# A change to a kernel

A Trainium2 kernel in raw Bass. Each change is traced through the code before it is run; then its result is given, and at the end why.

## The inputs

From the reference program:

~~~python
D_MODEL = 1024
BATCH = 1
SEQ = 256
DEPTH = 1
GRID_W = 64
CTX_LEN = 256
N_HEADS = 6
QK_NOPE_DIM = 128
QK_ROPE_DIM = 64
V_HEAD_DIM = 128
Q_LORA_RANK = 384
KV_LORA_RANK = 256
MLA_WIDTH = N_HEADS * V_HEAD_DIM
FOURIER_GROUPS = 4
FOURIER_GROUP_DIM = 64
FOURIER_WIDTH = FOURIER_GROUPS * FOURIER_GROUP_DIM
MIX_WIDTH = MLA_WIDTH + FOURIER_WIDTH
IN_PROJ_WIDTH = FOURIER_WIDTH + Q_LORA_RANK + KV_LORA_RANK + QK_ROPE_DIM
ROPE_BASE = 10000.0
Q_BLOCK = 128
N_EXPERTS = 32
TOP_K = 4
D_FF = 1024
SWIGLU_LIMIT = 7.0
SWIGLU_ALPHA = 1.702
EXPERT_BLOCK = 128
RMS_EPS = 1e-6
N_MOD = 6
D_A = D_MODEL // 2
GMLP_GROUPS = 4
GMLP_CHUNK = 128
D_B = D_MODEL // 2
CONV_WIDTH = 31
HEAD_DIM = 64
N_HEADS_2 = D_MODEL // 128
D_C = N_HEADS_2 * HEAD_DIM
MOBA_BLOCK = 256
MOBA_TOPK = 3
Q_CHUNK = 128
N_BRANCH = 3
D_BRANCH = 512
W_IN_COLS = 3 * D_A + 3 * D_B + 4 * D_C + N_BRANCH * D_MODEL
ALPHA = (2 * DEPTH) ** 0.25
BETA = (8 * DEPTH) ** -0.25
LN_EPS = 1e-5
DEPTH_3 = 2
N_MOD_3 = 9
def setup_inputs(seed=0):
    out = dict(first_inputs(seed))
    for name, value in second_inputs(seed + 1).items():
        if name != "x":
            out[name + "_2"] = value
    for name, value in third_inputs(seed + 2).items():
        if name != "x":
            out[name + "_3"] = value
    return out
def setup_inputs(seed=0):
    import zlib
    import numpy as np
    out = dict(_drawn_inputs(seed))
    spreads = {}
    factors = {'norm_ffn_post': 2.742,
     'norm_q_lat': 6.343,
     'b_gate': 8.0,
     'b_up': 8.0,
     'b_down': 8.0,
     'mod_b_3': 5.453,
     'norm_g_3': 3.539,
     'pool_scale_3': 6.277,
     'diff_lambda_3': 8.0,
     'diff_subln_g_3': 7.573}
    for name, (base, spread) in spreads.items():
        noise = np.random.default_rng([zlib.crc32(name.encode()), seed]).standard_normal(out[name].shape)
        drawn = base * np.exp(spread * noise) if base else spread * noise
        out[name] = jnp.asarray(drawn.astype(out[name].dtype))
    for name, factor in factors.items():
        out[name] = (out[name] * factor).astype(out[name].dtype)
    return out
~~~

## The kernel

This version passes the check below. Parts that the changes do not touch are left out, as marked.

~~~python
from contextlib import ExitStack, contextmanager
import concourse.bass as bass
import numpy as np
from concourse import mybir
F32 = mybir.dt.float32
F32R = mybir.dt.float32r
I32 = mybir.dt.int32
ALU = mybir.AluOpType
ACT = mybir.ActivationFunctionType
AX = mybir.AxisListType.X
P = 128
D = 1024
SEQ = 256
TT = SEQ // P
KT = D // P
RMS_EPS = 1e-6
LN_EPS = 1e-5
PIECE = 1024
H_MLA, NOPE, ROPE, VDIM = 6, 128, 64, 128
# ... lines 20 to 22 left out
E, TOPK, DFF = 32, 4, 1024
LIMIT, SWISH = 7.0, 1.702
SLOTS = 64
ITEMS = E + SEQ * TOPK // SLOTS
ROWS = 4
W2, D_A, CONV, H2, DH2 = 8192, 512, 31, 8, 64
ALPHA = 2.0 ** 0.25
LAYERS, DFF3, MODS3 = 2, 2816, 9
# ... lines 31 to 33 left out
TABLES = {"ident": 128, "cos1": 256, "sin1": 256, "turn1": 64, "dft_c": 512, "dft_s": 512, "group_c": 128,
          "group_s": 128, "upper": 128, "dist": 512, "count": 1024, "cos3": 256, "sin3": 256, "turn3": 128,
          "slot": 128, "fold": 64, "item": 64}
# ... lines 37 to 43 left out
class Signal:
    def __init__(self, nc, name, unit=1):
        self.sem, self.unit = nc.alloc_semaphore(name=name), unit
        self.sent, self.seen, self.turn, self.base = 0, {}, 0, 0
    def up(self):
        self.sent += self.unit
        return self.sem, self.unit
    def own(self, back=0):
        return self.sem, self.turn + (self.sent - back * self.unit)
    def next(self, eng, n=1):
        who = eng.engine
        self.seen[who] = self.seen.get(who, self.base) + n * self.unit
# ... lines 56 to 61 stand in the diff
def turns(eng, count, *per_turn):
    with eng.Fori(0, count) as i:
        before = [(s.sent, s.seen.get(eng.engine, s.base)) for s, _ in per_turn]
        for s, n in per_turn:
            s.turn = i * (n * s.unit)
        yield i
        for (s, n), (sent, seen) in zip(per_turn, before):
            s.turn = 0
            dsent, dseen = s.sent - sent, s.seen.get(eng.engine, s.base) - seen
            assert dsent in (0, n * s.unit) and dseen in (0, n * s.unit) and dsent + dseen, (s.sem, dsent, dseen)
            if dsent:
                s.sent += (count - 1) * n * s.unit
            if dseen:
                s.seen[eng.engine] += (count - 1) * n * s.unit
class Core:
    def __init__(self, ctx, nc, ins, out):
        self.nc, self.ins, self.out, self.ctx = nc, ins, out, ctx
        self.bank = [ctx.enter_context(nc.psum_tensor(f"bank{b}", [P, 512], F32)) for b in range(8)]
        self.filled = [Signal(nc, f"filled{b}") for b in range(8)]
        self.emptied = [Signal(nc, f"emptied{b}") for b in range(8)]
        sb = lambda name, shape: ctx.enter_context(nc.sbuf_tensor(name, shape, F32))
        self.stage_signals = []
        self.x = sb("x", [P, TT, D])
        self.hT = sb("hT", [P, KT, SEQ])
        self.ident = sb("ident", [P, P])
        self.ones = sb("ones", [P, P])
        self.vec, n = {}, 0
# ... lines 89 to 94 left out
    def hold(self, name, shape):
        return self.ctx.enter_context(self.nc.sbuf_tensor(name, shape, F32, side="right"))
# ... lines 97 to 100 left out
    def first_w_in_2(self, sp):
        w_in = self.ins["w_in_2"].rearrange("(k p) n -> p k n", p=P)
        for s in range(2):
            sp.dma_start(self.ring[:, s, :].rearrange("p (k n) -> p k n", k=KT), w_in[:, :, s * 512:(s + 1) * 512])\
                .then_inc(*self.slot_in[s].up())
    def column(self, name, at=0, n=1):
        a = self.vec[name] + at
        return self.cols[:, a:a + n]
    def claim(self, pe, b):
        if self.filled[b].sent:
            pe.wait_ge(self.emptied[b].sem, self.filled[b].turn + self.filled[b].sent)
    def read(self, eng, b):
        return self.emptied[b].sem, self.filled[b].turn + self.filled[b].seen[eng.engine]
# ... lines 114 to 116 left out
class Stage:
    def __init__(self, core, name):
        self.core, self.nc, self.name, self.ctx = core, core.nc, name, ExitStack()
    def __enter__(self):
        self.ctx.__enter__()
        for signal in self.core.filled + self.core.emptied:
            signal.base, signal.seen = signal.sent, {}
        return self
    def __exit__(self, *a):
        return self.ctx.__exit__(*a)
    def sb(self, name, shape, dtype=F32):
        return self.ctx.enter_context(self.nc.sbuf_tensor(f"{self.name}_{name}", shape, dtype))
    def sem(self, name, unit=1):
        signal = Signal(self.nc, f"{self.name}_{name}", unit)
        self.core.stage_signals.append(signal)
        return signal
    def landed(self, name):
        return self.sem(name, 16)
    def block(self):
        return self.ctx.enter_context(self.nc.Block())
class Constants:
    def __init__(self, core, st):
        self.core, self.nc, self.ins = core, core.nc, core.ins
        self.tiles = []
        for group in VECTORS:
            total, first = sum(r for _, r in group), core.vec[group[0][0]]
# ... lines 143 to 156 left out
        for tile, landed, rows, _, group, a in self.tiles:
# ... lines 158 to 168 left out
    def scalar(self, act):
        nc, core = self.nc, self.core
        act.wait_ge(*self.c_in.next(act, len(CONDITIONS)))
        act.wait_ge(*self.zeroed.next(act))
        for k in range(2):
            nc.scalar.activation(core.cpad[:, :, k], self.craw[:, k, :], ACT.Silu).then_inc(*self.conditioned.up())
        nc.scalar.activation(core.cact[:], self.craw[:, 2, :], ACT.Silu)
    def tensor(self, pe):
        nc, core = self.nc, self.core
        for n, (tile, landed, rows, _, group, _) in enumerate(self.tiles):
            b = 5 + n % 3
            pe.wait_ge(*landed.next(pe, len(group)))
            core.claim(pe, b)
            nc.tensor.transpose(core.bank[b][:, 0:rows], tile[0:rows, :], core.ident[0:rows, 0:rows])\
                .then_inc(*core.filled[b].up())
    def vector(self, dve):
        nc, core = self.nc, self.core
        for n, (_, _, rows, first, _, _) in enumerate(self.tiles):
            b = 5 + n % 3
            dve.wait_ge(*core.filled[b].next(dve))
            nc.vector.tensor_copy(core.cols[:, first:first + rows], core.bank[b][:, 0:rows])\
                .then_inc(*core.emptied[b].up())
def add_rows(dve, signal, c, src, dst, first=True, before=(None, None), bias=None):
    vec, half, done = dve, PIECE // 2, list(before)
# ... lines 193 to 206 left out
class SideSums:
    def __init__(self, st, w, first, n_pieces, acc, n_turns, slot=None, bias=None):
        self.st, self.rows, self.acc, self.first = st, KT // 2, acc, first
        self.per_turn = n_pieces // n_turns
        self.n_pieces, self.before, self.n_turns = n_pieces, n_pieces % n_turns, n_turns
        assert self.before >= 1
        self.w = w.rearrange("(p j) n -> p j n", j=KT)
        self.slot = slot or [st.sb(f"side_w{s}", [P, self.rows, PIECE]) for s in range(2)]
        self.w_in = [st.landed(f"side_in{s}") for s in range(2)]
        self.w_used = [st.sem(f"side_used{s}") for s in range(2)]
        self.step = st.sem("side_step")
# ... lines 218 to 223 left out
    def gpsimd(self, pool):
        def load(s, cols):
            self.st.nc.gpsimd.dma_start(self.slot[s][:], self.w[:, s * self.rows:(s + 1) * self.rows, cols])\
                .then_inc(*self.w_in[s].up())
# ... lines 228 to 254 left out
    def vector(self, dve):
        for n in range(self.before):
            self.piece(dve, n)
# ... lines 258 to 260 left out
class Norm:
    def __init__(self, st, x, hT, scale=None, shift=None, tag="", normalise=False, xn=None):
        self.st, self.x, self.hT, self.scale, self.shift = st, x, hT, scale, shift
# ... lines 264 to 283 left out
        core = self.st.core
# ... lines 285 to 296 left out
        nc, core = self.st.nc, self.st.core
# ... lines 298 to 320 left out
        nc, core = self.st.nc, self.st.core
# ... lines 322 to 332 left out
def rms_residual(st, act, dve, banks, row, y, junk, small, sig):
    nc, core = st.nc, st.core
    taken, mean, root, inv, step = sig
    if act is not None:
        for t in range(TT):
            for n in range(2 if banks else 0):
# ... lines 339 to 342 left out
                act.wait_ge(*core.read(act, b))
# ... lines 344 to 359 left out
def mla(core):
    nc, ins = core.nc, core.ins
    tab = ins["tables"]
    with Stage(core, "mla") as st:
# ... lines 364 to 402 left out
        with Stage(core, "mla_norm") as s0:
# ... lines 404 to 434 left out
            def _(pool):
                prep.gpsimd(pool)
                nc.gpsimd.memset(wf[:], 0.0)
                nc.gpsimd.memset(brows[:], 0.0).then_inc(*zeroed.up())
            def modulated(eng, first, run):
                eng.wait_ge(*columns.next(eng, 3))
                eng.wait_ge(*core.emptied[5].ahead(len(prep.tiles) // 3 + 1))
# ... lines 442 to 445 left out
            def _(act):
# ... lines 447 to 453 left out
                for b in (2, 3):
                    act.wait_ge(*core.emptied[b].ahead(2))
# ... lines 456 to 458 left out
            def _(dve):
# ... lines 460 to 464 left out
                for b in (0, 1):
                    dve.wait_ge(*core.emptied[b].ahead(2))
# ... lines 467 to 497 left out
        with Stage(core, "mla_heads") as s1:
# ... lines 499 to 523 left out
            step = s1.sem("step")
            post = [s1.sem(f"post_{n}") for n in ("taken", "mean", "root", "inv", "step")]
            SC = float(NOPE + ROPE) ** -0.5
# ... lines 527 to 855 left out
            def _(act):
# ... lines 857 to 897 left out
                def exponents(h):
                    for t in range(TT):
                        b, i = 3 + 2 * (h % 2) + t, h * TT + t
                        act.wait_ge(*top.next(act))
                        nc.scalar.activation(prob[h % 2][:, t, :], bank[b][:], ACT.Exp, bias=soft[:, 1, i:i + 1],
                                             scale=SC, accum_out=soft[:, 2, i:i + 1])\
# ... lines 904 to 932 left out
        norm = Norm(st, core.x, core.hT, core.mod1[:, 5, :], core.mod1[:, 4, :])
# ... lines 934 to 936 left out
        rounds, ends, before = [st.sb(n, [P, E]) for n in ("rounds", "ends", "before")]
# ... lines 938 to 942 left out
        step, shifted, exped, gated, masked = [st.sem(n) for n in ("step", "shifted", "exped", "gated", "masked")]
        block = st.block()
        @block.sync
        def _(sp):
            sp.dma_start(wr[:], ins["w_router"].rearrange("(k p) n -> p k n", p=P)).then_inc(*w_in.up())
            sp.dma_start(br[:], ins["b_router"].partition_broadcast(P)).then_inc(*b_in.up())
            sp.dma_start(upper[:], ins["tables"][:, AT["upper"]:AT["upper"] + P]).then_inc(*b_in.up())
            sp.dma_start(item_no[:], ins["tables"][:, AT["item"]:AT["item"] + ITEMS + 1]).then_inc(*b_in.up())
            for m in range(3):
                weights.load(sp, 0, m)
# ... lines 953 to 977 left out
        def _(act):
            norm.scalar(act)
            for t in range(TT):
                act.wait_ge(*shifted.next(act))
                nc.scalar.activation(buf["expo"][:, t, :], buf["rank"][:, t, :], ACT.Exp).then_inc(*exped.up())
# ... lines 983 to 1046 left out
    def __init__(self, st):
        self.nc, self.ins, self.parts = st.nc, st.core.ins, KT // ROWS
        self.raw = [st.sb(f"raw{i}", [P, ROWS, D]) for i in range(3 * self.parts)]
        self.landed = [st.sem(f"landed{i}").sem for i in range(3 * self.parts)]
    def load(self, sp, which, m, free=None):
        which = which if not isinstance(which, int) else slice(which, which + 1)
        for q in range(self.parts):
            p = self.parts * m + q
            if free is not None:
                free(p)
            source = self.ins[("w_gate", "w_up", "w_down")[m]][which, ROWS * q * P:ROWS * (q + 1) * P, :]
            self.nc.sync.dma_start(self.raw[p][:], source.rearrange("o (p k) n -> p (o k) n", p=P))\
                .then_inc(self.landed[p], 16)
def experts_tiled(core, y, gatesT, info, first_slot, expert_of, weights_of, n_items, ends_of, weights):
    nc, ins = core.nc, core.ins
    PARTS, C, HALF = KT // ROWS, 512, 64
    PIECES = 3 * PARTS
    raw, landed = weights.raw, weights.landed
    with Stage(core, "tiled") as st:
# ... lines 1066 to 1068 left out
        xs, gate, up, sig, act_s = [st.sb(n, [P, KT * SLOTS]) for n in ("xs", "gate", "up", "sig", "act_s")]
# ... lines 1070 to 1078 left out
            def _(pool):
                nc.gpsimd.memset(zero[:], 0.0)
            @block.tensor
            def _(pe):
                for t in range(TT):
                    for n in range(2):
                        b = 4 + 2 * t + n
                        core.claim(pe, b)
                        for j in range(4):
                            last = nc.tensor.transpose(core.bank[b][:, j * P:(j + 1) * P],
                                                       core.hT[:, 4 * n + j, t * P:(t + 1) * P], core.ident[:])
                        last.then_inc(*core.filled[b].up())
            @block.scalar
            def _(act):
                for t in range(TT):
                    act.wait_ge(*core.filled[4 + 2 * t].next(act))
                    nc.scalar.activation(h_rows[:, t, 0:C], core.bank[4 + 2 * t][:], ACT.Copy)\
                        .then_inc(*core.emptied[4 + 2 * t].up())
            @block.vector
            def _(dve):
                for t in range(TT):
                    dve.wait_ge(*core.filled[5 + 2 * t].next(dve))
                    nc.vector.tensor_copy(h_rows[:, t, C:], core.bank[5 + 2 * t][:])\
                        .then_inc(*core.emptied[5 + 2 * t].up())
        LEAST = E
        items = nc.values_load(n_items[0:1, 0:1], min_val=LEAST, max_val=ITEMS)
        sem = lambda n: st.sem(n).sem
# ... lines 1106 to 1108 left out
        g_taken, u_taken, g_ready, sig_ready, act_ready = [sem(n) for n in (
            "g_taken", "u_taken", "g_ready", "sig_ready", "act_ready")]
# ... lines 1111 to 1113 left out
        start, own = sem("start"), sem("own")
        OWN = 9
        slots_in, bias_in = st.landed("slots_in"), st.landed("bias_in")
        block = st.block()
        G, U, Y, X = 4, 5, 6, 7
        turned = lambda b: core.bank[b][:].rearrange("p (j h s) -> p j h s", h=2, s=SLOTS)
        tiles = lambda a: a[:].rearrange("p (j h s) -> p j h s", h=2, s=SLOTS)
        def adjacent(j):
            first = j // ROWS * ROWS * P + j % ROWS
# ... lines 1123 to 1128 left out
        def expert_at(eng, e):
            at = weights_of[0:1, e:e + 1] if isinstance(e, int) else weights_of[0:1, bass.ds(e, 1)]
            return eng.value_load(at, min_val=0, max_val=E - 1)
        @block.sync
        def _(sp):
            sp.dma_start(slot_no[:], ins["tables"][:, AT["slot"]:AT["slot"] + 2 * SLOTS]).then_inc(*slots_in.up())
            sp.dma_start(bd[:], ins["b_down"]).then_inc(*bias_in.up())
            def ended(e):
                at = ends_of[0:1, e:e + 1] if isinstance(e, int) else ends_of[0:1, bass.ds(e, 1)]
                return sp.value_load(at, min_val=1, max_val=ITEMS)
            def load(e, m):
                last = ended(e - 1)
                which = slice(e, e + 1) if isinstance(e, int) else bass.ds(e, 1)
                weights.load(sp, which, m, lambda p: sp.wait_ge(used[p], last))
# ... lines 1143 to 1151 left out
        def _(pe):
# ... lines 1153 to 1171 left out
            def down(e):
                after(pe, act_ready, e + 1)
                product(expert_at(pe, e), 2, Y, lambda kt: tiles(act_s)[:, kt % 4, kt // 4, :])
# ... lines 1175 to 1259 left out
        def _(dve):
# ... lines 1261 to 1270 left out
            def owner(e, more=0):
                at = slice(e + more, e + more + 1) if isinstance(e, int) else bass.ds(e + more, 1)
# ... lines 1273 to 1277 left out
            def expert(e, first):
                mine, following = owner(e), owner(e, 1)
# ... lines 1280 to 1327 left out
def experts(core):
    nc, ins = core.nc, core.ins
    with Stage(core, "experts") as st:
# ... lines 1331 to 1337 left out
        weights = ExpertWeights(st)
        route(core, gatesT, info, first_slot, expert_of, weights_of, n_items, ends_of, weights)
        core.ring = core.hold("ring", [P, 2, 4096])
        core.slot_in = [Signal(nc, f"slot_in{s}", 16) for s in range(2)]
# ... lines 1342 to 1350 left out
            def _(sp):
                sp.dma_start(post[:], ins["norm_ffn_post"].partition_broadcast(P)).then_inc(*gain_in.up())
            @block.scalar
            def _(act):
                rms_residual(s1, act, None, None, None, y, junk, small, sig)
            @block.vector
            def _(dve):
                dve.wait_ge(*gain_in.next(dve))
                nc.vector.tensor_tensor(post[:], post[:], core.gate1[:, 1, :], ALU.mult).then_inc(*step.up())
                dve.wait_ge(*step.own())
                rms_residual(s1, None, dve, None, post[:], y, None, small, sig)
def second(core):
    nc, ins = core.nc, core.ins
    tab = ins["tables"]
    with Stage(core, "second") as st:
        pT = core.big
        A_U, A_V, A_G, B_VAL, B_GLU, B_G, C_Q, C_K, C_V, C_G, MERGE = range(0, 44, 4)
# ... lines 1368 to 1372 left out
        ring = core.ring
# ... lines 1374 to 1397 left out
        norm = Norm(st, core.x, core.hT)
        S = {n: st.sem(n) for n in ("padded", "sig_glu", "conv", "silu_a", "silu_b", "silu_c", "var", "dev",
                                       "av_ready", "step", "z_ready", "neg_top", "exped", "prob_ready",
                                       "centred", "squared", "chan_var", "chan_dev", "scaled", "cv_ready", "yb_ready",
                                       "mixed", "out_var", "out_dev")}
        slopes = [2.0 ** -(8.0 * (h + 1) / H2) for h in range(H2)]
        SC = DH2 ** -0.5
        block = st.block()
# ... lines 1406 to 1563 left out
        def _(pool):
            side.gpsimd(pool)
            nc.gpsimd.memset(glu[:, :, 0:CONV - 1], 0.0).then_inc(*S["padded"].up())
        @block.scalar
        def _(act):
# ... lines 1569 to 1584 left out
            run(flat(B_G), flat(B_G), ACT.Silu).then_inc(*S["silu_b"].up())
            take(24, 2, ACT.Copy)
            run(flat(C_G), flat(C_G), ACT.Silu).then_inc(*S["silu_c"].up())
# ... lines 1588 to 1605 left out
            for h in range(H2):
                b = h % 2
                act.wait_ge(*core.filled[b].next(act))
                if h >= 2:
                    act.wait_ge(*core.filled[2 + b].ahead(9 + h // 2))
# ... lines 1611 to 1616 left out
        def _(dve):
# ... lines 1618 to 1635 left out
            dve.wait_ge(*core.read(dve, 4))
            then(vec.scalar_tensor_tensor(core.mod3[:, 0, 1, :], core.mod3[:, 0, 1, :], 1.0,
                                          core.column("norm_g_3", 0, KT), ALU.add, ALU.mult))
            for n in range(2):
                half = core.gate3[0][:, n * 512:(n + 1) * 512]
# ... lines 1641 to 1643 left out
                dve.wait_ge(*core.read(dve, 5 + n))
# ... lines 1645 to 1664 left out
            for t in range(TT):
# ... lines 1666 to 1669 left out
                dve.wait_ge(*core.read(dve, 5 + t))
# ... lines 1671 to 1677 left out
            for h in range(H2):
# ... lines 1679 to 1683 left out
                dve.wait_ge(*core.read(dve, b))
# ... lines 1685 to 1688 left out
            for g in range(4):
# ... lines 1690 to 1692 left out
                if g == 0:
                    dve.wait_ge(*core.filled[5].ahead(6))
# ... lines 1695 to 1700 left out
            dve.wait_ge(*core.read(dve, 5))
# ... lines 1702 to 1706 left out
            dve.wait_ge(*core.read(dve, 6))
# ... lines 1708 to 1721 left out
            dve.wait_ge(*core.read(dve, 6))
# ... lines 1723 to 1739 left out
            for b in range(4):
                dve.wait_ge(*core.emptied[b].ahead(9))
            for n in range(3):
                for q in range(4):
                    b = 4 + q
                    gate, mixed = tiles(MERGE + 8 * n + 2 * q, 2), mixedT[:, 2 * q:2 * q + 2, :]
                    src = bank[b][:].rearrange("p (f n) -> p f n", f=2)
                    dve.wait_ge(*core.filled[b].next(dve))
                    if n == 0:
                        vec.tensor_tensor(mixed, src, gate, ALU.mult).then_inc(*core.emptied[b].up())
                        dve.wait_ge(*core.read(dve, b))
                    else:
                        vec.tensor_tensor(gate, src, gate, ALU.mult).then_inc(*core.emptied[b].up())
                        dve.wait_ge(*core.read(dve, b))
# ... lines 1754 to 1758 left out
            for t in range(TT):
                for n in range(2):
# ... lines 1761 to 1764 left out
                    dve.wait_ge(*core.read(dve, b))
# ... lines 1766 to 1773 left out
class FfnWeights:
    F = 256
    def __init__(self, core):
        flat = core.big[:].rearrange("p a b -> p (a b)")
        self.ins = core.ins
        self.wgu = flat[:, 0:8192].rearrange("p (s m k n) -> p s m k n", s=2, m=2, k=KT)
        self.wd = flat[:, 8192:12288].rearrange("p (s f n) -> p s f n", s=2, f=2)
        self.spare = flat[:, 12288:16384]
        self.gu_in = [Signal(core.nc, f"gu_in{s}", 16) for s in range(2)]
        self.wd_in = [Signal(core.nc, f"wd_in{s}", 16) for s in range(2)]
    @staticmethod
    def slots(layer, which):
        return (0, 1) if which == 0 else (1, 0)
    def load_gu(self, sp, layer, which, s, at):
        w_gu = self.ins["ffn_w_gu_3"][layer, which].rearrange("(k p) n -> p k n", p=P)
        for m in range(2):
            sp.dma_start(self.wgu[:, s, m], w_gu[:, :, at(m * DFF3)]).then_inc(*self.gu_in[s].up())
    def load_wd(self, sp, layer, which, s, at):
        sp.dma_start(self.wd[:, s], self.ins["ffn_w_down_3"][layer, which][at(0), :]
                     .rearrange("(f p) n -> p f n", p=P)).then_inc(*self.wd_in[s].up())
    def step(self, n):
        return lambda o: slice(o + n * self.F, o + (n + 1) * self.F)
# ... lines 1796 to 1799 left out
def ffn(core, layer, which, scale, shift, gate, beside=None, following=None, early=None, finish=()):
    nc, ins = core.nc, core.ins
    F = FfnWeights.F
    steps = DFF3 // F
    weights = core.ffn_weights
    wgu, wd, gu_in, wd_in = weights.wgu, weights.wd, weights.gu_in, weights.wd_in
    A, B = weights.slots(layer, which)
    with Stage(core, f"ffn{layer}{which}") as st:
        actT = st.sb("actT", [P, 2, 2, SEQ])
        silu = st.sb("silu", [P, 4, SEQ])
        norm = Norm(st, core.x, core.hT, scale, shift,
                    xn=None if beside else core.ring[:, 0, 0:TT * D].rearrange("p (t n) -> p t n", t=TT))
        wd_used, silu_ready, step = st.sem("wd_used"), st.sem("silu_ready"), st.sem("step")
        n_turns = (steps - 3) // 2
# ... lines 1814 to 1820 left out
        sums = beside and beside[3]
        block = st.block()
        @block.gpsimd
        def _(pool):
            if pool_row is not None:
                (gate_row, own), = [(g, o) for _, _, g, o in finish if o is not None]
                nc.gpsimd.dma_start(pool_row[:], own.partition_broadcast(P)).then_inc(*pool_row_in.up())
            if side:
                side.gpsimd(pool)
            if pool_row is not None:
                pool.wait_ge(*pool_row_in.next(pool))
                pool.wait_ge(*raw_gate.next(pool, 2))
                nc.gpsimd.tensor_tensor(gate_row[:], gate_row[:], pool_row[:], ALU.mult).then_inc(*gate_done.up())
        @block.sync
        def _(sp):
            if early:
                early(sp)
            with turns(sp, (steps - 3) // 2, *[(x, 2) for x in gu_in], *[(x, 1) for x in wd_in],
                       (core.filled[5], 1), (core.filled[7], 1), (wd_used, 2)) as i:
                for n, s in enumerate((A, B)):
                    at = lambda o: bass.ds(i * (2 * F) + (2 * F + n * F + o), F)
                    sp.wait_ge(*core.filled[5 + 2 * s].next(sp))
                    weights.load_gu(sp, layer, which, s, at)
                    sp.wait_ge(*wd_used.next(sp))
                    weights.load_wd(sp, layer, which, s, at)
            sp.wait_ge(*core.filled[5 + 2 * A].next(sp))
            weights.load_gu(sp, layer, which, A, weights.step(steps - 1))
            sp.wait_ge(*wd_used.next(sp))
            weights.load_wd(sp, layer, which, A, weights.step(steps - 1))
            if following:
                sp.wait_ge(*core.filled[5 + 2 * B].next(sp))
                weights.load_gu(sp, *following, B, weights.step(0))
                sp.wait_ge(*wd_used.next(sp))
                weights.load_wd(sp, *following, B, weights.step(0))
                sp.wait_ge(*core.filled[5 + 2 * A].next(sp))
                weights.load_gu(sp, *following, A, weights.step(1))
                sp.wait_ge(*core.filled[3].ahead(2))
                weights.load_wd(sp, *following, A, weights.step(1))
        @block.tensor
        def _(pe):
            bank = core.bank
            norm.tensor(pe)
            def up(s):
                pe.wait_ge(*gu_in[s].next(pe, 2))
# ... lines 1865 to 1873 left out
            def down(s, start=False, stop=False):
                pe.wait_ge(*wd_in[s].next(pe))
# ... lines 1876 to 1887 left out
                if not stop:
                    last.then_inc(*wd_used.up())
# ... lines 1890 to 1928 left out
        def _(act):
            norm.scalar(act)
            def silus(s):
                for b in (4 + 2 * s, 5 + 2 * s):
                    act.wait_ge(*core.filled[b].next(act))
                    nc.scalar.activation(silu[:, b - 4, :], core.bank[b][:, 0:SEQ], ACT.Silu)\
                        .then_inc(*silu_ready.up())
            silus(A)
            silus(B)
            with turns(act, (steps - 3) // 2, *[(core.filled[b], 1) for b in range(4, 8)], (silu_ready, 4)):
                silus(A)
                silus(B)
            silus(A)
            n = 0
            for i, (part, _, gate_row, own) in enumerate(finish):
                act.wait_ge(*core.filled[b_of(n)].next(act))
                nc.scalar.activation(cond_rows[i][:], core.bank[b_of(n)][:], ACT.Copy)\
                    .then_inc(*core.emptied[b_of(n)].up())
                n += 1
                for h in range(2):
                    act.wait_ge(*core.filled[b_of(n)].next(act))
                    nc.scalar.activation(gate_row[:, h * 512:(h + 1) * 512], core.bank[b_of(n)][:], ACT.Copy,
                                         scale=1.0 if part == 1 else 0.5).then_inc(*core.emptied[b_of(n)].up())
                    if own is not None:
                        act.wait_ge(*core.read(act, b_of(n)))
# ... lines 1954 to 1956 left out
        def _(dve):
            vec = nc.vector
            norm.vector(dve)
            def products(s):
                for f in range(2):
                    b = 4 + 2 * s + f
                    dve.wait_ge(*silu_ready.next(dve))
                    vec.tensor_tensor(actT[:, s, f, :], silu[:, b - 4, :], core.bank[b][:, SEQ:], ALU.mult)\
                        .then_inc(*core.emptied[b].up())
            products(A)
            products(B)
            if side:
                side.vector(dve)
            with turns(dve, n_turns, *[(core.emptied[b], 1) for b in range(4, 8)], (silu_ready, 4),
                       *(side.turn if side else ())) as i:
                for n, s in enumerate((A, B)):
                    products(s)
                    if side:
                        side.vector_turn(dve, i, n)
            products(A)
            for b in spare_banks:
                core.filled[b].passed(dve, (steps - 1) // 2 + (3 * len(finish) - spare_banks.index(b) + 1) // 2)
            n = 3 * len(finish)
            for part, to, *_ in finish:
                b = b_of(n)
                columns = core.bank[b][:].rearrange("p (j q h r) -> p q r h j", j=4, q=2, h=2)
                by_half = lambda a: a.rearrange("p (h j) -> p h j", h=2)
                dve.wait_ge(*core.filled[b].next(dve))
                vec.tensor_copy(by_half(core.mod3[:, to, 2 * part, :]), columns[:, 0, 0]).then_inc(*step.up())
                vec.scalar_tensor_tensor(by_half(core.mod3[:, to, 2 * part + 1, :]), columns[:, 1, 0], 1.0,
                                         by_half(core.column("norm_g_3", (to * 3 + part) * KT, KT)), ALU.add, ALU.mult)\
                    .then_inc(*core.emptied[b].up())
                n += 1
# ... lines 1990 to 1995 stand in the diff
        for n in range(2):
            b, o = 2 * t + n, slice(n * 512, (n + 1) * 512)
            dve.wait_ge(*core.filled[b].next(dve))
            vec.tensor_tensor(junk[:, t, o], core.bank[b][:], gate[:, o], ALU.mult).then_inc(*core.emptied[b].up())
            dve.wait_ge(*core.read(dve, b))
            vec.tensor_tensor(core.x[:, t, o], core.x[:, t, o], junk[:, t, o], ALU.add).then_inc(*step.up())
def pool_mixer(core, scale, shift, gate):
    nc, ins = core.nc, core.ins
    EDGE, L = 8, SEQ + 16
    with Stage(core, "pool") as st:
        hp, sa, sb_ = [st.sb(n, [P, KT, L]) for n in ("padded", "sums_a", "sums_b")]
        dT = core.hT
        pw = st.sb("pw", [P, 4, 2, 256])
        inv = st.sb("inv", [P, 4, SEQ])
        norm = Norm(st, core.x, hp[:, :, EDGE:EDGE + SEQ], scale, shift)
        w_in, inv_in = st.landed("w_in"), st.landed("inv_in")
        edges, diff, step = st.sem("edges"), st.sem("diff"), st.sem("step")
        block = st.block()
        @block.sync
        def _(sp):
            sp.dma_start(pw[:], ins["pool_w_3"].rearrange("g (k p) n -> p g k n", p=P)).then_inc(*w_in.up())
            sp.dma_start(inv[:], core.ins["tables"][:, AT["count"]:AT["count"] + 1024]
                         .rearrange("p (g n) -> p g n", g=4)).then_inc(*inv_in.up())
        @block.gpsimd
        def _(pool):
            nc.gpsimd.memset(hp[:, :, 0:EDGE], 0.0).then_inc(*edges.up())
            nc.gpsimd.memset(hp[:, :, L - EDGE:L], 0.0).then_inc(*edges.up())
        @block.scalar
        def _(act):
            norm.scalar(act)
        @block.tensor
        def _(pe):
            norm.tensor(pe)
# ... lines 2029 to 2041 left out
        def _(dve):
            vec = nc.vector
            norm.vector(dve)
            for b in (0, 1):
                dve.wait_ge(*core.read(dve, b))
# ... lines 2047 to 2050 left out
            sums = [hp, sa, sb_, sa, sb_]
            for g in range(4):
                half = 1 if g == 0 else 1 << (g - 1)
                lo, a = 1 << g, 2 * g
                if g == 0:
                    left, right = hp[:, :, 0:L - 1], hp[:, :, 1:L]
                    out = sa[:, :, 1:L]
                else:
                    left = sums[g][:, a:, lo - half:L - lo - half]
                    right = sums[g][:, a:, lo + half:L - lo + half]
                    out = sums[g + 1][:, a:, lo:L - lo]
                vec.tensor_tensor(out, left, right, ALU.add).then_inc(*step.up())
# ... lines 2063 to 2067 left out
                vec.tensor_tensor(dT[:, a:a + 2, :], dT[:, a:a + 2, :], hp[:, a:a + 2, EDGE:EDGE + SEQ],
                                  ALU.subtract).then_inc(*diff.up())
# ... lines 2070 to 2072 left out
def diff_attention(core, wqk, qk_in, scale, shift, gate):
    nc, ins = core.nc, core.ins
    SC = DH3 ** -0.5
    with Stage(core, "diff") as st:
        wv = core.big[:].rearrange("p a b -> p (a b)")[:, 0:8192].rearrange("p (k n) -> p k n", k=KT)
        ring = core.ring[:].rearrange("p s n -> p (s n)")
# ... lines 2079 to 2092 left out
        norm = Norm(st, core.x, core.hT, scale, shift, xn=ring[:, 5120:7168].rearrange("p (t n) -> p t n", t=TT))
# ... lines 2094 to 2096 left out
        S = {n: st.sem(n) for n in ("turned", "lam_sum", "lam_exp", "neg_top", "mixed", "prob_ready", "o_sq",
                                       "o_mean", "o_root", "o_ready", "step", "exped")}
        block = st.block()
        w = ins["diff_w_qkv_3"].rearrange("(k p) n -> p k n", p=P)
        @block.sync
        def _(sp):
# ... lines 2103 to 2108 left out
            sp.wait_ge(*core.filled[6].ahead(1))
            sp.dma_start(w_o, ins["diff_w_o_3"].rearrange("(k p) n -> p k n", p=P)).then_inc(*o_in.up())
            for b in (6, 7):
                sp.wait_ge(*core.filled[b].ahead(TT))
            core.ffn_weights.first_steps(sp, 1, 1)
        @block.tensor
        def _(pe):
# ... lines 2116 to 2119 left out
            def turned(q):
                core.copied(pe, q % 4)
                b = 4 + q % 2
                core.claim(pe, b)
                for f in range(2):
                    last = nc.tensor.matmul(bank[b][:, f * SEQ:(f + 1) * SEQ], turn[:], qk[:, 2 * q + f, :],
                                            start=True, stop=True)
                last.then_inc(*core.filled[b].up())
# ... lines 2128 to 2173 left out
            pe.wait_ge(*S["turned"].next(pe, KT))
# ... lines 2175 to 2204 left out
        def _(act):
# ... lines 2206 to 2213 left out
            for t in range(TT):
                for n in range(2):
                    act.wait_ge(*core.filled[6 + n].next(act))
                    run(v[:, t, n * 512:(n + 1) * 512], bank[6 + n][:], ACT.Copy).then_inc(*core.emptied[6 + n].up())
# ... lines 2218 to 2245 left out
        def _(dve):
# ... lines 2247 to 2313 left out
            dve.wait_ge(*core.read(dve, 6))
            dve.wait_ge(*core.read(dve, 7))
# ... lines 2316 to 2342 left out
        block = st.block()
        @block.sync
        def _(sp):
            sp.dma_start(gain[:], ins["final_g_3"].partition_broadcast(P)).then_inc(*gain_in.up())
            for t in range(TT):
                sp.wait_ge(*done.next(sp))
                sp.dma_start(core.out[:, t, :], y[:, t, :]).then_inc(*stored.up())
            sp.wait_ge(*stored.next(sp, TT))
        @block.scalar
        def _(act):
            for t in range(TT):
                nc.scalar.activation(y[:, t, :], core.x[:, t, :], ACT.Square, accum_out=small[:, t:t + 1])\
                    .then_inc(*sum_sq.up())
            act.wait_ge(*mean_sq.next(act))
            nc.scalar.activation(small[:, 4:4 + TT], small[:, 2:2 + TT], ACT.Sqrt).then_inc(*root.up())
# ... lines 2358 to 2369 left out
def third(core):
    w = core.ins["mod_w_3"]
    with Stage(core, "third") as st:
        core.gate3 += [st.sb(f"gate{n}", [P, D]) for n in (1, 2, 3)]
        part = lambda layer, n: (core.mod3[:, layer, 2 * n + 1, :], core.mod3[:, layer, 2 * n, :], core.gate3[n][:])
        b_row = lambda layer: core.ins["mod_b_3_row"][layer * MODS3 * D:(layer + 1) * MODS3 * D]
        with Stage(core, "layer0") as s0:
            sums = s0.sb("sums", [P, 6 * PIECE])
            ffn(core, 0, 0, *part(0, 0), (w[0], 3, 6, sums, b_row(0)), following=(0, 1),
                finish=[(1, 0, core.gate3[1], core.ins["pool_scale_3"]), (2, 0, core.gate3[2], None)])
        pool_mixer(core, *part(0, 1))
        last_gate = core.gate3[2]
        with Stage(core, "layer1") as s0:
            sums = s0.sb("sums", [P, MODS3 * PIECE])
            core.gate3[2] = core.gate3[3]
            ffn(core, 0, 1, *part(0, 2)[0:2], last_gate[:], (w[1], 0, MODS3, sums, b_row(1)), following=(1, 0),
                finish=[(n, 1, core.gate3[n], None) for n in range(3)])
        with Stage(core, "diff_weights") as s0:
            wqk = s0.sb("wqk", [P, KT, 2 * D])
            qk_in = s0.landed("qk_in")
# ... lines 2390 to 2398 stand in the diff
    with Stage(core, "store") as st:
        stored = st.landed("stored")
        block = st.block()
        @block.sync
        def _(sp):
            sp.dma_start(core.out, core.x[:]).then_inc(*stored.up())
            sp.wait_ge(*stored.next(sp))
def first(core):
    nc, ins = core.nc, core.ins
    with Stage(core, "first") as st:
        core.mod1, core.gate1 = st.sb("mod1", [P, 6, KT]), st.sb("gate1", [P, 2, D])
        core.cpad = st.sb("cpad", [P, KT, 32])
        mla(core)
        experts(core)
def program(nc, ins, out):
    with ExitStack() as ctx:
        core = Core(ctx, nc, ins, out)
        first(core)
        core.clear_signals()
        with Stage(core, "cond") as st:
# ... lines 2419 to 2421 left out
            core.ffn_weights = FfnWeights(core)
# ... lines 2423 to 2425 left out
def tables():
    t = {}
    t["ident"] = np.eye(P)
    grid_w, half = 64, ROPE // 2
    n = np.arange(SEQ)
    inv = (1.0 / (np.float32(10000.0) ** (np.arange(0, half, 2, dtype=np.float32) / np.float32(half)))).astype(np.float32)
# ... lines 2432 to 2445 left out
    scale = 1.0 / np.sqrt(SEQ * 64)
    t["group_c"] = np.kron(np.eye(2), np.cos(a)) * scale
# ... lines 2448 to 2465 left out
    t["slot"] = np.tile(np.arange(2 * SLOTS) % SLOTS, (P, 1))
# ... lines 2467 to 2507 left out
~~~

## The check

Each version is built for the chip and then run in the instruction-level simulator with its race detector on. The run must end, and the outputs must be finite and agree with the reference within bounds. A version can fail by a data race, a semaphore race, a deadlock, NaN or inf, wrong values, a read of memory that it has not written, or a refusal by the build. The simulator fills memory that was never written with NaN and refuses most reads of bytes that still belong to an earlier tile. The race detector takes semaphore waits and drains, with what follows from them, as order. Queue order serves between TensorE's matmuls and transposes, except in the row-tile case below; on another engine it does not order a compute instruction's write after an earlier compute instruction's read, whatever the distance. It also counts as data races, when nothing orders them, two engines on one PSUM bank and 32-partition quadrant, reads included; two matmuls from different row tiles of one tiling mode into one bank and quadrant; and two Pool instructions in which different Q7 cores both read or both write the same 16 partitions, the cores being counted from each operand's start partition. A wait on an engine's compute instruction covers its earlier compute instructions. Most reads of SBUF or PSUM bytes last written under another tensor's name are refused, padding included.

## Change 1, to the kernel above

~~~diff
--- before.py
+++ after.py
@@ -56,6 +56,8 @@
         return self.sem, self.turn + self.seen[who]
     def passed(self, eng, n):
         self.next(eng, n)
+    def catch_up(self, eng, other):
+        self.seen[eng.engine] = self.seen[other.engine]
     def ahead(self, n=1):
         return self.sem, self.base + n * self.unit
 @contextmanager
@@ -1990,6 +1992,208 @@
             for b in (2, 3):
                 core.filled[b].passed(dve, 1)
             residual(core, dve, gate, norm.xn, step)
+class Seven:
+    ORDER = ("p1", "p2", "p6", "p7", "p5", "p3", "p4")
+    HALF = KT // 2
+    def __init__(self, st, hT, turned, sums):
+        self.st, self.nc, self.hT, self.t, self.s = st, st.nc, hT, turned, sums
+        self.t_ready, self.summed, self.p1_ready = [st.sem(n) for n in ("t_ready", "summed", "p1_ready")]
+    def vector_tokens(self, dve):
+        core, half = self.st.core, self.HALF
+        for b in range(4):
+            dve.wait_ge(*core.emptied[b].ahead(1))
+        b11, b12 = self.hT[:, 0:half, 0:P], self.hT[:, 0:half, P:]
+        b21, b22 = self.hT[:, half:, 0:P], self.hT[:, half:, P:]
+        t1, t2, t3, t4 = [self.t[:, i] for i in range(4)]
+        vec = self.nc.vector
+        vec.tensor_tensor(t1, b12, b11, ALU.subtract).then_inc(*self.t_ready.up())
+        dve.wait_ge(*self.t_ready.own())
+        vec.tensor_tensor(t2, b22, t1, ALU.subtract).then_inc(*self.t_ready.up())
+        vec.tensor_tensor(t3, b22, b12, ALU.subtract).then_inc(*self.t_ready.up())
+        dve.wait_ge(*self.t_ready.own(1))
+        vec.tensor_tensor(t4, t2, b21, ALU.subtract).then_inc(*self.t_ready.up())
+    def gpsimd_weights(self, pool, w, slot):
+        half, s = self.HALF, self.s[slot]
+        a11, a21, a12, a22 = w[:, :, 0:half, 0:P], w[:, :, 0:half, P:], w[:, :, half:, 0:P], w[:, :, half:, P:]
+        op = lambda i, a, b, f: self.nc.gpsimd.tensor_tensor(s[:, i], a, b, f).then_inc(*self.summed.up())
+        op(0, a21, a22, ALU.add)
+        op(2, a11, a21, ALU.subtract)
+        pool.wait_ge(*self.summed.own(1))
+        op(1, s[:, 0], a11, ALU.subtract)
+        pool.wait_ge(*self.summed.own())
+        op(3, a12, s[:, 1], ALU.subtract)
+    def tensor(self, pe, w, slot, first):
+        core, half, t, s, hT = self.st.core, self.HALF, self.t, self.s[slot], self.hT
+        block = lambda f, r: lambda m, k: w[:, m, half * r + k, f * P:(f + 1) * P]
+        total = lambda i: lambda m, k: s[:, i, m, k, :]
+        mine = lambda r, c: lambda k: hT[:, half * r + k, c * P:(c + 1) * P]
+        turned = lambda i: lambda k: t[:, i, k, :]
+        factors = {"p1": (block(0, 0), mine(0, 0)), "p2": (block(0, 1), mine(1, 0)), "p3": (total(3), mine(1, 1)),
+                   "p4": (block(1, 1), turned(3)), "p5": (total(0), turned(0)), "p6": (total(1), turned(1)),
+                   "p7": (total(2), turned(2))}
+        for i, name in enumerate(self.ORDER):
+            b = 4 + i // 2
+            if i % 2 == 0:
+                core.claim(pe, b)
+            if name == "p6":
+                if first:
+                    pe.wait_ge(*self.t_ready.next(pe, 4))
+                pe.wait_ge(*self.summed.next(pe, 4))
+            left, right = factors[name]
+            for m in range(2):
+                o = (i % 2) * 2 * P + m * P
+                for k in range(half):
+                    last = self.nc.tensor.matmul(core.bank[b][:, o:o + P], left(m, k), right(k),
+                                                 start=k == 0, stop=k == half - 1)
+            if i % 2 or name == "p4":
+                last.then_inc(*core.filled[b].up())
+    def scalar(self, act, out):
+        core = self.st.core
+        act.wait_ge(*core.filled[4].next(act))
+        self.nc.scalar.activation(out[:, 0, :, 0:P], core.bank[4][:, 0:2 * P].rearrange("p (m n) -> p m n", m=2),
+                                  ACT.Copy).then_inc(*self.p1_ready.up())
+    def vector(self, dve, out, u, step):
+        core, vec = self.st.core, self.nc.vector
+        p = {name: core.bank[4 + i // 2][:, (i % 2) * 2 * P:(i % 2 + 1) * 2 * P].rearrange("p (m n) -> p m n", m=2)
+             for i, name in enumerate(self.ORDER)}
+        c11, c12, c21, c22 = out[:, 0, :, 0:P], out[:, 0, :, P:], out[:, 1, :, 0:P], out[:, 1, :, P:]
+        u2, u3, u4 = [u[:, i] for i in range(3)]
+        op = lambda o, a, b, f=ALU.add: vec.tensor_tensor(o, a, b, f)
+        core.filled[4].passed(dve, 1)
+        dve.wait_ge(*self.p1_ready.next(dve))
+        dve.wait_ge(*core.filled[5].next(dve))
+        op(u2, c11, p["p6"]).then_inc(*step.up())
+        op(c11, c11, p["p2"]).then_inc(*core.emptied[4].up())
+        dve.wait_ge(*step.own())
+        op(u3, u2, p["p7"]).then_inc(*core.emptied[5].up())
+        dve.wait_ge(*core.filled[6].next(dve))
+        op(u4, u2, p["p5"]).then_inc(*step.up())
+        dve.wait_ge(*core.read(dve, 5))
+        op(c22, u3, p["p5"])
+        dve.wait_ge(*step.own())
+        op(c12, u4, p["p3"]).then_inc(*core.emptied[6].up())
+        dve.wait_ge(*core.filled[7].next(dve))
+        op(c21, u3, p["p4"], ALU.subtract).then_inc(*core.emptied[7].up())
+        dve.wait_ge(*core.read(dve, 7))
+def ffn_seven(core, layer, which, scale, shift, gate, early=None):
+    nc = core.nc
+    F = FfnWeights.F
+    steps = DFF3 // F
+    weights = core.ffn_weights
+    wgu, wd, gu_in, wd_in = weights.wgu, weights.wd, weights.gu_in, weights.wd_in
+    A, B = weights.slots(layer, which)
+    with Stage(core, f"ffn{layer}{which}") as st:
+        actT = st.sb("actT", [P, 2, 2, SEQ])
+        gu = st.sb("gu", [P, 2, 2, SEQ])
+        u = st.sb("u", [P, 3, 2, P])
+        norm = Norm(st, core.x, core.hT, scale, shift,
+                    xn=weights.spare[:, 0:TT * D].rearrange("p (t n) -> p t n", t=TT))
+        seven = Seven(st, core.hT, weights.spare[:, TT * D:].rearrange("p (i k n) -> p i k n", i=4, n=P),
+                      [core.ring[:, s, :].rearrange("p (i m k n) -> p i m k n", i=4, m=2, n=P) for s in range(2)])
+        wd_used, silu_ready, act_ready, step = [st.sem(n) for n in ("wd_used", "silu_ready", "act_ready", "step")]
+        n_turns = (steps - 3) // 2
+        block = st.block()
+        @block.sync
+        def _(sp):
+            if early:
+                early(sp)
+            def load(s, at):
+                sp.wait_ge(*core.filled[7].next(sp))
+                weights.load_gu(sp, layer, which, s, at)
+                sp.wait_ge(*wd_used.next(sp))
+                weights.load_wd(sp, layer, which, s, at)
+            with turns(sp, n_turns, *[(x, 2) for x in gu_in], *[(x, 1) for x in wd_in], (core.filled[7], 2),
+                       (wd_used, 2)) as i:
+                for n, s in enumerate((A, B)):
+                    load(s, lambda o: bass.ds(i * (2 * F) + (2 * F + n * F + o), F))
+            load(A, weights.step(steps - 1))
+        @block.gpsimd
+        def _(pool):
+            def sums(s, again=True):
+                pool.wait_ge(*gu_in[s].next(pool, 2))
+                if again:
+                    pool.wait_ge(*core.filled[7].next(pool))
+                seven.gpsimd_weights(pool, wgu[:, s], s)
+            for x in gu_in:
+                x.catch_up(pool, nc.tensor)
+            sums(A, False)
+            sums(B, False)
+            with turns(pool, n_turns, *[(x, 2) for x in gu_in], (core.filled[7], 2), (seven.summed, 8)):
+                sums(A)
+                sums(B)
+            sums(A)
+        @block.tensor
+        def _(pe):
+            bank = core.bank
+            norm.tensor(pe)
+            def up(s, first=False):
+                pe.wait_ge(*gu_in[s].next(pe, 2))
+                seven.tensor(pe, wgu[:, s], s, first)
+            def down(s, start=False, stop=False):
+                pe.wait_ge(*wd_in[s].next(pe))
+                pe.wait_ge(*act_ready.next(pe))
+                for t in range(TT):
+                    for n in range(2):
+                        b = 2 * t + n
+                        if start:
+                            core.claim(pe, b)
+                        for f in range(2):
+                            last = nc.tensor.matmul(bank[b][:], actT[:, s, f, t * P:(t + 1) * P],
+                                                    wd[:, s, f, n * 512:(n + 1) * 512],
+                                                    start=start and f == 0, stop=stop and f == 1)
+                        if stop:
+                            last.then_inc(*core.filled[b].up())
+                if not stop:
+                    last.then_inc(*wd_used.up())
+            up(A, True)
+            up(B)
+            down(A, start=True)
+            with turns(pe, n_turns, *[(x, 2) for x in gu_in], *[(x, 1) for x in wd_in],
+                       *[(core.filled[b], 2) for b in range(4, 8)], (wd_used, 2), (seven.summed, 8), (act_ready, 2)):
+                up(A)
+                down(B)
+                up(B)
+                down(A)
+            up(A)
+            down(B)
+            down(A, stop=True)
+        @block.scalar
+        def _(act):
+            norm.scalar(act)
+            def silus(again=True):
+                if again:
+                    act.wait_ge(*act_ready.next(act))
+                seven.scalar(act, gu)
+                act.wait_ge(*core.emptied[7].next(act))
+                nc.scalar.activation(gu[:, :, 0, :], gu[:, :, 0, :], ACT.Silu).then_inc(*silu_ready.up())
+            silus(False)
+            silus()
+            with turns(act, n_turns, (core.filled[4], 2), (core.emptied[7], 2), (silu_ready, 2), (act_ready, 2),
+                       (seven.p1_ready, 2)):
+                silus()
+                silus()
+            silus()
+        @block.vector
+        def _(dve):
+            norm.vector(dve)
+            seven.vector_tokens(dve)
+            def products(s, again=True):
+                if again:
+                    dve.wait_ge(*act_ready.own())
+                seven.vector(dve, gu, u, step)
+                dve.wait_ge(*silu_ready.next(dve))
+                nc.vector.tensor_tensor(actT[:, s], gu[:, :, 0, :], gu[:, :, 1, :], ALU.mult).then_inc(*act_ready.up())
+            products(A, False)
+            products(B)
+            with turns(dve, n_turns, *[(core.filled[b], 2) for b in range(4, 8)],
+                       *[(core.emptied[b], 2) for b in range(4, 8)], (step, 4), (silu_ready, 2), (act_ready, 2),
+                       (seven.p1_ready, 2)):
+                products(A)
+                products(B)
+            products(A)
+            for b in (2, 3):
+                core.filled[b].passed(dve, 1)
+            residual(core, dve, gate, norm.xn, step)
 def residual(core, dve, gate, junk, step):
     vec = core.nc.vector
     for t in range(TT):
@@ -2390,9 +2594,9 @@
             def load_qk(sp):
                 sp.dma_start(wqk[:], core.ins["diff_w_qkv_3"].rearrange("(k p) n -> p k n", p=P)[:, :, 0:2 * D])\
                     .then_inc(*qk_in.up())
-            ffn(core, 1, 0, *part(1, 0), early=load_qk)
+            ffn_seven(core, 1, 0, *part(1, 0), early=load_qk)
             diff_attention(core, wqk, qk_in, *part(1, 1))
-        ffn(core, 1, 1, *part(1, 2))
+        ffn_seven(core, 1, 1, *part(1, 2))
     final_norm(core)
 def store(core):
     nc = core.nc
~~~

### Trace

1. The diff, in order.
 - `Signal.catch_up` copies one engine's seen count to another.
 - `class Seven` adds token sums `t` in `weights.spare`, weight sums `s` in `core.ring`, products in banks 4 to 7, results in `gu` and temporaries in `u`. Its semaphores are `t_ready`, `summed`, `p1_ready`.
 - `ffn_seven` has new loops on SP, Pool, PE, ACT and DVE, with `act_ready`, `silu_ready`, `wd_used`, `step`.
 - `third` calls `ffn_seven` for (1,0) and (1,1).

2. `catch_up`. The gpsimd block is declared before the tensor block, so `seen[tensor]` still holds the count consumed by the preceding ffn. Two loads already issued per slot lie ahead of it. Pool's `next(pool, 2)` then adds 32, the same target as PE's `next(pe, 2)`. This agrees with `load_gu`, which issues two DMAs of 16.

3. Algebra. With `block(f, r)`, A11=(0,0), A12=(0,1), A21=(1,0), A22=(1,1); the slices in `gpsimd_weights` match. The sums are S1=A21+A22, S2=S1-A11, S3=A11-A21, S4=A12-S2. The token side is T1=B12-B11, T2=B22-T1, T3=B22-B12, T4=T2-B21. The products are A11B11, A12B21, S4B22, A22T4, S1T1, S2T2, S3T3. Then C11=P1+P2, C12=P1+P6+P5+P3, C21=P1+P6+P7-P4, C22=P1+P6+P7+P5. This is a correct seven-product form.

4. Shapes. `spare` holds 4096 floats: 2048 for `xn` and 4*4*128=2048 for `t`. Each ring slot is 4*2*4*128=4096. A product takes 2*128 columns, so two fill a 512-column bank; p4 uses half of bank 7. `out[:, 0, :, 0:P]` is [P, 2, 128], matching the bank view. Each DVE operation has one PSUM input at most, and Pool touches only SBUF, as the Trainium skill's PSUM page requires. All operands start at partition 0.

5. PSUM groups. Each group runs k=0..3 to completion before another begins. A later `start` in the bank clears bits, not data, per the PSUM page, so p1 survives p2. `filled` rises at i=1, 3, 5 and at p4: once per bank per step.

6. Loop counts. `steps`=11 and `n_turns`=4, giving 2+8+1=11 `up` calls. SP's `filled[7]` waits are relative 1..8 in the loop and 9 last. Load A for step 2 follows `filled[7]`=1 and `wd_used`=1 (down of step 0); load B for step 3 follows 2 and 2. The last load waits for step 8, the prior A user. Pool has 2+8+1 sums. ACT waits `act_ready` 1, then 8 in turns, then 1, reaching 10. PE waits 1+8+2=11, equal to DVE's eleven increments. Each `turns` tuple matches: `summed` 8, `step` 4, `act_ready` 2, `p1_ready` 2.

7. Can a weight slot be overwritten while Pool reads it? SP waits for `filled[7]`. PE raises it after `summed.next(pe, 4)`, so Pool's four operations have ended. The same chain orders `s` reuse: p3 and the other users of `s` precede p4 on PE. It also keeps SP from incrementing `gu_in` past a pending Pool wait. Closed.

8. Pool sums. S2 reads S1 after `summed.own(1)`, which after two operations means the first. S4 reads S2 after `summed.own()`. In the token sums, t2 waits for t1, and `own(1)` after t3 covers t2 before t4 reads it.

9. `actT`. Products for step 2 overwrite slot A after `filled[7]` of up(2), and PE runs down(0) before up(2). Step 3 follows down(1) in the same way. The PE completion order and the waits close this. The last `down(B)` and `down(A)` use steps 9 and 10.

10. `gu` between engines. ACT writes p1 into c11; DVE waits `p1_ready`. DVE finishes with c21 and `emptied[7]`, which ACT awaits before the Silu. DVE waits `silu_ready`, multiplies and raises `act_ready`, which ACT awaits before its next p1 copy. ACT and DVE do not share bank 4 at once either: `p1_ready` precedes the DVE read there, and PE claims after `emptied[4]`.

11. DVE inside one step, first trip. The lines are:
 `op(u2, c11, p["p6"]).then_inc(*step.up())`
 `op(c11, c11, p["p2"]).then_inc(*core.emptied[4].up())`
 `dve.wait_ge(*step.own())`
 The first reads all of `gu[:, 0, :, 0:P]`; the second writes those bytes. Does any wait stand between them? None does: the `step` wait comes after the second. `p1_ready` and `filled[5]` both precede the first, so they order neither against the other. Transitive orders through PE or ACT cannot help, since the write is issued before any later wait. The check states that queue order outside TensorE does not order a write after an earlier read, whatever the distance. The pair is therefore an unordered read and write of c11. The increment on u2 itself does not help, because nobody consumes it before the write.

12. The remaining DVE pairs. u3 reads u2 after the `step` wait; u4 reads u2 and writes elsewhere. c22 reads u3 after `core.read(dve, 5)`. c12 reads u4 after `step.own()`; c21 reads u3. The closing `core.read(dve, 7)` covers earlier DVE work, so the next step's u2 write is ordered. The only in-place conflict is at c11, repeated in trips 0 to 10 of both calls.

13. First use of hT by PE. p1 starts before `t_ready` is awaited, so it relies on whatever `norm.tensor` waits for at its end; those lines are left out, and nothing is charged to them. DVE's token sums wait `emptied[0..3].ahead(1)`. `filled[3].ahead(2)` for the final fill in the old ffn agrees with one norm fill per bank.

14. Weighing. Counts, algebra and cross-engine chains close, with no cyclic wait found. The c11 read by u2 followed immediately by the in-place c11 update has no wait between. It exists on every schedule and is met in the first step of ffn (1,0), even if the values would come out right. The forecast is a reported data race on `gu`.

Verdict before the run: it fails with a data race (chance of passing: 10 in 100).

### Result

The version passed the check. It also gave the right result on a Trainium2 chip.

## Why change 1 passed

A near version failed with a data race:

~~~text
RaceCondition: Single-core race (core 0)
READ(big) without proper synchronization with prior op WRITE(big) that updates gu_in0 to 368, but this READ only waited on gu_in0 >= 352 since its last clear or decrement (112 increments before that are not counted). The prior op is SDMA packets on HWDGE queue of SP (qSPDynamicHW) engines 0,1,2,3,4,5,6,7,8,9,10,11,12,13,14,15 (#357 on engine 0).
[cut]
~~~

From that version to this one:

~~~diff
--- before.py
+++ after.py
@@ -57,4 +57,6 @@
     def passed(self, eng, n):
         self.next(eng, n)
+    def catch_up(self, eng, other):
+        self.seen[eng.engine] = self.seen[other.engine]
     def ahead(self, n=1):
         return self.sem, self.base + n * self.unit
@@ -2113,4 +2115,6 @@
                     pool.wait_ge(*core.filled[7].next(pool))
                 seven.gpsimd_weights(pool, wgu[:, s], s)
+            for x in gu_in:
+                x.catch_up(pool, nc.tensor)
             sums(A, False)
             sums(B, False)
~~~

The easiest break is Pool's first wait on a weight slot. Pool never waited on `gu_in` before `ffn_seven`, so its seen count would start at `self.base`, 0, and `sums(A, False)` would wait for only 32. `Stage.__enter__` rebases only `filled` and `emptied`.

Slot 0 had 6 loads in (0,0) and 5 in (0,1), each two DMAs of 16: 352. The load for (1,0) takes it to 368 and 384. The near version's message names exactly this state: the write that updates `gu_in0` to 368, with order known only to 352. The pair is likely `load_gu` into `big` and `gpsimd_weights` reading `wgu`.

`x.catch_up(pool, nc.tensor)` copies PE's 352, so `next(pool, 2)` waits for 384. By (1,1) Pool and PE agree at 544 on slot 0 and at 512 on slot 1. The deciding rule, from code and message, is that a cumulative semaphore orders a read only when the wait reaches that DMA's own value.

The pair u2 reading `c11`, then `op(c11, c11, p["p2"])`, has no wait. The stated check rule predicts a report, yet none came; nothing printed explains this. For the chip, the Trainium skill's Vector page describes a drain after each op but adds that a next op that is not held starts earlier, so it does not settle this write after read. The chip result was right.

The trace in hindsight. Step 11 decided the forecast. It quoted `op(u2, c11, p["p6"])` and `op(c11, c11, p["p2"])` and correctly found no wait between them, and it applied the check's queue-order sentence as written. The run did not bear that out. Step 14 turned that pair into a forecast report, with 10 in 100 left for passing, and this was too strong. The printed code alone adds no closing wait. What could be weighed beforehand was VectorE's strict FIFO queue and the Vector page's drain, though these speak for the chip and not for the detector, and the page lets an op that is not held start earlier.

Step 2 visited the real risk and closed it rightly, but without the absolute values: PE stands at 352 and Pool's target is 384. Its phrase "Two loads already issued per slot" holds only if a load means one DMA; one `load_gu`, made of two DMAs, is ahead per slot. Step 14 counted this closure only within "Counts, algebra and cross-engine chains close". The second reading in step 12, that `c11` is the only such in-place pair in the step, holds; the passing version still has that pair.

To carry over. When an engine first waits on a cumulative semaphore that earlier stages have already raised, compute its first wait value and compare it with the value of the exact DMA it depends on. For a same-engine VectorE write straight after a read of the same bytes, a missing wait alone did not produce a failure here.
